# A change to a kernel

A Trainium2 kernel in raw Bass. Each change is traced through the code before it is run; then its result is given, and at the end why.

## The inputs

From the reference program:

~~~python
D_MODEL = 1024
BATCH = 1
SEQ = 128
DEPTH = 2
DEC_BATCH = 1
DEC_SEQ = 128
PAST_LEN = 128
GRID_W = 64
ROPE_BASE = 10000.0
HEAD_DIM = 64
A_HEADS = 6
A_KV_HEADS = 2
A_GROUP = A_HEADS // A_KV_HEADS
WINDOW = 128
WBLK = 128
B_HEADS = 4
NA_KH = 8
NA_KW = 16
C_HEADS = 6
C_Q_RANK = 256
C_KV_RANK = 128
C_NOPE = 64
C_ROPE = 32
C_V = 64
MIX_W = (A_HEADS + B_HEADS + C_HEADS) * HEAD_DIM
IN_WIDTHS = (A_HEADS * HEAD_DIM, A_KV_HEADS * HEAD_DIM, A_KV_HEADS * HEAD_DIM,
             B_HEADS * HEAD_DIM, B_HEADS * HEAD_DIM, B_HEADS * HEAD_DIM,
             C_Q_RANK, C_KV_RANK, C_ROPE)
IN_COLS = sum(IN_WIDTHS)
HEAD_SCALE = HEAD_DIM ** -0.5
C_SCALE = (C_NOPE + C_ROPE) ** -0.5
QBLK = 128
N_EXPERTS = 64
TOP_K = 6
MOE_GROUPS = 8
MOE_TOPK_GROUPS = 4
D_EXPERT = 256
D_SHARED = 256
ROUTED_SCALE = 2.5
MOE_BLK = 128
NEG = -1e30
EPS = 1e-6
kernel_name = "hybrid_dit_prefix_step"
~~~

The reference program's inputs, by name, type and shape:

~~~text
x_prompt: float32 [1, 128, 1024]
x_sample: float32 [1, 128, 1024]
cache_a_k: float32 [1, 2, 128, 2, 64]
cache_a_v: float32 [1, 2, 128, 2, 64]
cache_b_k: float32 [1, 2, 128, 4, 64]
cache_b_v: float32 [1, 2, 128, 4, 64]
cache_c_kv: float32 [1, 2, 128, 128]
cache_c_krope: float32 [1, 2, 128, 32]
c: float32 [1, 1024]
c_ctx: float32 [1024]
norm1_g: float32 [2, 1024]
norm2_g: float32 [2, 1024]
w_ada: float32 [2, 1024, 6144]
b_ada: float32 [2, 6144]
w_in: float32 [2, 1024, 1824]
a_sink: float32 [2, 6]
b_rpb: float32 [2, 4, 15, 31]
c_q_norm_g: float32 [2, 256]
c_w_uq: float32 [2, 256, 576]
c_kv_norm_g: float32 [2, 128]
c_w_ukv: float32 [2, 128, 768]
w_out: float32 [2, 1024, 1024]
router_w: float32 [2, 1024, 64]
router_bias: float32 [2, 64]
exp_w_gate: float32 [2, 64, 1024, 256]
exp_w_up: float32 [2, 64, 1024, 256]
exp_w_down: float32 [2, 64, 256, 1024]
sh_w_gate: float32 [2, 1024, 256]
sh_w_up: float32 [2, 1024, 256]
sh_w_down: float32 [2, 256, 1024]
final_norm_g: float32 [1024]
~~~

## The kernel

This version passes the check below. Parts that the changes do not touch are left out, as marked.

~~~python
from contextlib import ExitStack
import numpy as np
import concourse.bass as bass
from concourse import mybir
F32 = mybir.dt.float32
BF16 = mybir.dt.bfloat16
I32 = mybir.dt.int32
ALU = mybir.AluOpType
ACT = mybir.ActivationFunctionType
AX = mybir.AxisListType
P = 128
DEPTH, D, T = 2, 1024, 128
KD = D // P
NG = 2
# ... lines 15 to 21 left out
O_QA, O_KA, O_VA, O_QB, O_KB, O_VB, O_CQ, O_CKV, O_KR, IN_COLS = OFF
NZ = IN_COLS // 4
HEAD_SCALE = HD ** -0.5
C_SCALE = CD ** -0.5
# ... lines 26 to 29 left out
E, TOP_K, GROUPS, TOP_G, DE = 64, 6, 8, 4, 256
PER = E // GROUPS
ROUTED_SCALE = 2.5
XU = 32
NU = E + XU + 2
FEW = {"S": 1, "D": 2, "Q": 4}
# ... lines 36 to 39 left out
LOOP = 10
# ... lines 41 to 59 left out
    for i, (kind, u) in enumerate(ORDER):
# ... lines 61 to 73 left out
    place, before, holds = [], [], {}
# ... lines 75 to 127 left out
    for kind, u in ORDER:
# ... lines 129 to 133 left out
def backbone(nc, I, consts, skew, rows, O):
    y_prompt, y_sample, new_ak, new_av, new_bk, new_bv, new_ckv, new_kr = O
    ctx = ExitStack()
    with ctx:
# ... lines 138 to 151 left out
        def sem(name):
            return ctx.enter_context(nc.semaphore(name))
        ring_buf = sb("ring", [P, NSLOT * SLOT])
        ring = ring_buf[:].rearrange("p (q w) -> p q w", q=NSLOT)
        xt = sb("xt", [P, KD, NG * T])
# ... lines 157 to 161 left out
        h2 = attn[:, 0:NG * D].rearrange("p (t d) -> p t d", t=NG)
# ... lines 163 to 167 left out
        csilu = sb("csilu", [P, KD, 32])
        ada_sb = sb("ada_sb", [P, 512])
        ctanh = sb("ctanh", [P, NG, KD])
# ... lines 171 to 173 left out
        ms = sb("ms", [P, NG])
        parts = sb("parts", [P, NG, 2])
        rs = sb("rs", [P, NG])
        rdiag = sb("rdiag", [P, NG, T])
        shr = sb("shr", [P, NG * E])
# ... lines 179 to 187 left out
        st = sb("st", [P, 4])
# ... lines 189 to 218 left out
        lg = score_view([NG, E])
        mask = shr[:].rearrange("p (t e) -> p t e", t=NG)
# ... lines 221 to 233 left out
        inr = count_view([E], XU)
# ... lines 235 to 240 left out
        key = list_view([3], E)
        kdiag = list_view([E], E)
        cmpk = list_view([E], E)
        place = list_view([2], E)
        ohr = list_view([E], E)
# ... lines 246 to 256 left out
        sa = moe_view([512])
        ysb = moe_view([D])
        sht = moe_view([2, NG * T])
        shift_rows = kt_buf[:, KEYT * KH * T - NG * D:]
        x1g = kt_buf[:, 0:KD * NG * T].rearrange("p (c n) -> p c n", c=KD)
        last_gains = heads[:, 0:D]
        root = rdiag
# ... lines 264 to 266 left out
        ps = ctx.enter_context(nc.psum_tensor("ps", [P, 8, 512], F32))
        ident = tbl[:, C_ID:C_ID + P]
        xview = ps[:, 0:4, :].rearrange("p b (c n) -> p (b c) n", c=2)
# ... lines 270 to 295 left out
        s_const = sem("s_const")
        s_x = sem("s_x")
        s_vec, s_more_vec = sem("s_vec"), sem("s_more_vec")
        s_small, s_gain, s_router = sem("s_small"), sem("s_gain"), sem("s_router")
        s_skew, s_bias = sem("s_skew"), sem("s_bias")
        s_shift = sem("s_shift")
        s_ring = [sem(f"s_ring{q}") for q in range(NSLOT)]
# ... lines 303 to 322 stand in the diff
            p = PLACE_OF[n]
            return (behind[l] * SLOT // CHUNK + p) % RCH if p < RCH else p
        def last_use(n):
# ... lines 326 to 333 left out
        def down_of(c):
            return chunk(c).rearrange("p (k d) -> p k d", k=2)
# ... lines 336 to 342 left out
        def load_of(part, i, e):
            return LOADS.index((part, i, e))
# ... lines 345 to 400 left out
        def copy_set(eng, n, on_act):
            kind, i = head_sets[n]
            bank = (n + 2) % 6
            scale = 1.0
# ... lines 405 to 411 left out
            else:
                d, at = (P, i) if kind == "q" else (CD, PAIRS + i)
                scale = HEAD_SCALE if kind == "q" else C_SCALE
# ... lines 415 to 422 left out
        def _(sp):
# ... lines 424 to 469 left out
            for l in range(DEPTH):
                w_in, w_out = I["w_in"][l], I["w_out"][l]
                es = entries[l]
                for i, ent in enumerate(es):
# ... lines 474 to 485 left out
                    if i >= NSLOT:
                        before = es[i - NSLOT]
                        if before[0] == "ada":
                            sp.wait_ge(S["ada_mm"], ada_count(before))
                        elif before[0] == "in":
                            sp.wait_ge(S["win_mm"], NWIN * l + before[1] + 1)
                        elif before == ("opening", 2):
                            sp.wait_ge(S["half_mm"], 3)
                        elif before == ("opening", 3):
                            sp.wait_ge(S["half_mm"], 4)
                            sp.wait_ge(S["win_mm"], 2)
                        else:
                            sp.wait_ge(S["win_mm"], before[1])
# ... lines 499 to 521 left out
                        gain_loads(l)
                        attention_loads(l)
                        router_loads(l)
                def load(part, e, c, there):
# ... lines 526 to 534 stand in the diff
                    for g, name in enumerate(("sh_w_gate", "sh_w_up")):
                        sp.dma_start(sh_gate_up[:, g], I[name][l].rearrange("(k p) f -> p k f", p=P)
                                     ).then_inc(s_shared, 16)
                for n in range(AHEAD):
# ... lines 539 to 544 left out
                    if p in (0, 3):
                        before = es[p // 3 - NSLOT]
                        sp.wait_ge(S["ada_mm"] if before[0] == "ada" else S["win_mm"],
# ... lines 548 to 550 left out
                    if p == 6:
                        sp.wait_ge(S["y_mm"], KD * (l + 1))
                    if p == WIDE_C:
                        sp.wait_ge(S["ssq"], 2 * l + 1)
# ... lines 555 to 561 left out
                for i, (kind, u) in enumerate(ORDER):
# ... lines 563 to 579 left out
                    if i == DOWN_LOAD:
# ... lines 581 to 583 left out
                        sp.dma_start(sh_down, I["sh_w_down"][l].rearrange("(k p) d -> p k d", p=P)).then_inc(s_shared, 16)
                    ids = []
                    waited = None
                    for part in PARTS:
                        halved = part == "down" and i == STEPS - 1
                        n = load_of(part, i, 0)
                        for e in range(FEW[kind]):
                            if BEFORE[n + e] is not None:
# ... lines 592 to 594 left out
                                    settle()
                                    waited = (part_b, step_b)
                            c = chunk_of(l, n + e)
# ... lines 598 to 609 stand in the diff
                sp.dma_start(y_prompt[0][:, h * 512:(h + 1) * 512], wide[:, 0, h * 512:(h + 1) * 512]).then_inc(s_y, 16)
                sp.wait_ge(S["fin_a"], h + 1)
                sp.dma_start(y_sample[0][:, h * 512:(h + 1) * 512], wide[:, 1, h * 512:(h + 1) * 512]).then_inc(s_y, 16)
# ... lines 613 to 615 left out
        def _(pool):
            def bias_table(l):
                for h in range(B_H):
                    for r in range(3):
# ... lines 620 to 622 left out
                        src = I["b_rpb"][l, h, rr:rr + 1, :].to_broadcast([GRID_W, RPB_C])
# ... lines 624 to 626 left out
            pool.memset(csilu[:], 0.0).then_inc(s_set, 1)
# ... lines 628 to 631 left out
            pool.dma_start(vec_rows[V_N2:V_QG, 0, :], I["norm2_g"][0].rearrange("(r p) -> r p", p=P)).then_inc(s_more_vec, 16)
            pool.dma_start(vec_rows[V_B:V_N1, 1, :], I["b_ada"][1].rearrange("(r p) -> r p", p=P)).then_inc(s_more_vec, 16)
            pool.dma_start(vec_rows[V_N1:V_N2, 1, :], I["norm1_g"][1].rearrange("(r p) -> r p", p=P)).then_inc(s_more_vec, 16)
            pool.dma_start(vec_rows[V_N2:V_QG, 1, :], I["norm2_g"][1].rearrange("(r p) -> r p", p=P)).then_inc(s_more_vec, 16)
# ... lines 636 to 641 left out
            for l in range(DEPTH):
                pool.wait_ge(S["ms"], 2 * l + 1)
                pool.tensor_tensor(rs[:], ms[:], mhalf[:, 0:NG], ALU.pow).then_inc(S["rs"], 1)
                if l == 0:
                    pool.wait_ge(S["half_mm"], 4)
# ... lines 647 to 674 left out
                pool.tensor_tensor(rs[:], ms[:], mhalf[:, 0:NG], ALU.pow).then_inc(S["rs"], 1)
# ... lines 676 to 679 left out
            pool.tensor_tensor(rs[:], ms[:], mhalf[:, 0:NG], ALU.pow).then_inc(S["rs"], 1)
        @block.tensor
        def _(pe):
# ... lines 683 to 798 left out
            for l in range(DEPTH):
# ... lines 800 to 994 left out
                def norm2_of(k):
# ... lines 996 to 998 left out
                    if k == KD - 1:
                        pe.wait_ge(S["sq"], sq_before(2 * l + 2) + KD)
                        squares_of(KD - 1, 0).then_inc(S["ssq"], 1)
                    pe.wait_ge(S["x1g"], KD * l + k + 1)
# ... lines 1003 to 1005 left out
                    if k == KD - 1:
                        last.then_inc(S["logit"], 1)
                for c in range(KD):
                    if c >= 4:
                        pe.wait_ge(S["x1"], KD * l + c - 3)
                    if c == 0:
                        out_product(1, 0, 4)
                        pe.wait_ge(s_ring[slots[l][("out", 1)]], ring_count(l, ("out", 1)))
                        pe.wait_ge(S["ot_d"], 4 * l + 4)
# ... lines 1015 to 1018 left out
                for t in range(NG):
                    for c in range(KD):
                        pe.matmul(ps[:, 2 + 2 * t + c // 4, (c % 4) * P:(c % 4 + 1) * P], x1g[:, c, t * T:(t + 1) * T],
                                  ident, start=(c % 4 == 0), stop=False, is_transpose=True, skip_group_check=True)
                pe.wait_ge(s_shift, 32 * (l + 1))
                for t in range(NG):
                    pe.wait_ge(S["root"], 2 * l + t + 1)
                    for h in range(2):
                        last = pe.matmul(ps[:, 2 + 2 * t + h, :], root[:, t, :],
                                         shift_rows.rearrange("p (c g n) -> p g c n", c=KD, g=NG)[:, t, 4 * h:4 * h + 4, :],
                                         start=False, stop=True, skip_group_check=True)
                    last.then_inc(S["h2_s"], 1)
                unread(1, 1, 1)
                pe.wait_ge(S["mask"], l + 1)
                pe.matmul(ps[:, 6, 0:E], tbl[:, C_UP:C_UP + P], mask[:, 0, :], start=True, stop=True)
                pe.matmul(ps[:, 6, E:2 * E], tbl[:, C_UP:C_UP + P], mask[:, 1, :], start=True, stop=False)
                pe.matmul(ps[:, 6, E:2 * E], ones[:], mask[:, 0, :], start=False, stop=True)\
                    .then_inc(S["pos_mm"], 1)
                for i in range(NG):
# ... lines 1038 to 1050 stand in the diff
                        last = pe.transpose(ps[0:E, 6, i * T:(i + 1) * T], src, ident)
                    last.then_inc(S["exp_t"], 1)
                def slots_by_unit():
                    pe.wait_ge(S["exp_c"], l + 1)
                    for i in range(4):
                        last = pe.matmul(ps[:, 7, i * E:(i + 1) * E], by_expert[:, i * T:(i + 1) * T], ohr[:],
                                         start=True, stop=True)
                    last.then_inc(S["unit_mm"], 1)
                def shared_gate_up(t):
                    pe.wait_ge(s_shared, 48 * l + 48)
                    pe.wait_ge(S["htn"], l + 1)
# ... lines 1062 to 1065 left out
                def shared_by_feature():
                    for c in range(2):
                        last = pe.transpose(ps[:, 7, c * T:(c + 1) * T], act_[:, 1, c * P:(c + 1) * P], ident)
# ... lines 1069 to 1075 left out
                def count_units():
                    pe.wait_ge(S["nb"], l + 1)
                    pe.matmul(ps[0:XU, 7, 128:128 + 2 * E], nbb[:, 0:XU], tbl[0:E, C_CUM:C_CUM + 2 * E],
                              start=True, stop=True).then_inc(S["cum_mm"], 1)
                def units_by_expert():
                    pe.wait_ge(S["inr"], l + 1)
                    pe.transpose(ps[0:E, 7, 0:XU], inr[:], ident[0:XU, 0:XU]).then_inc(S["one_t"], 1)
# ... lines 1083 to 1090 left out
                def gather(G):
                    pe.wait_ge(S["sel"], G + 1)
                    yield
                    for b in range(2):
                        for c in range(4 * b, 4 * b + 4):
                            for t in range(NG):
                                last = pe.matmul(ps[:, 4 + b, (c % 4) * P:(c % 4 + 1) * P],
                                                 h2[:, t, c * P:(c + 1) * P], pick[:, t, :],
                                                 start=(t == 0), stop=(t == NG - 1))
                        last.then_inc(S["ga" if b == 0 else "gb"], 1)
# ... lines 1101 to 1106 stand in the diff
                                n = load_of(part, i, e)
# ... lines 1108 to 1123 stand in the diff
                    for part, signal, b in (("gate", "gl", 6), ("up", "gu", 7)):
                        if end and b == 7:
                            add_step_before()
                            for _ in range(WARM_LAST):
                                pe.matmul(ps[:, 7, :], ident, tbl[:, 0:512], start=True, stop=True)
# ... lines 1129 to 1138 left out
                        if b == 7 and i == PLAN + 1:
                            pe.wait_ge(S["inr"], l + 1)
# ... lines 1141 to 1144 left out
                        for k in range(KD):
                            if k == 4 and b == 6 and i == 0:
                                pe.wait_ge(S["xgb"], G + 1)
# ... lines 1148 to 1151 left out
                        last.then_inc(S[signal], 1)
                    if i and not end:
# ... lines 1154 to 1156 left out
                    if not end:
                        g = gather(G + 1)
                        next(g)
                        next(g)
                    pe.wait_ge(S["sw"], G + 1)
                    pe.wait_ge(S["a"], J + 1)
                    for t in range(NG):
                        pe.transpose(ps[:, 7, t * T:(t + 1) * T], pickw[:, t, :], ident)
                    for c in range(2):
                        last = pe.transpose(ps[:, 7, 256 + c * P:256 + (c + 1) * P], act_[:, 0, c:DE:2], ident)
                    last.then_inc(S["tt"], 1)
                    if i == 0:
                        slots_by_expert()
                    if not end:
# ... lines 1171 to 1191 stand in the diff
                            count_units()
                        if b == 0 and i == PLAN + 1:
                            units_by_expert()
                        if b == 0 and i == PLAN + 2:
                            slots_beyond()
                        if b == 0 and i == SHARED[0] - 1:
# ... lines 1198 to 1205 stand in the diff
                next(g)
                next(g)
                order_experts()
# ... lines 1209 to 1218 left out
                pe.wait_ge(S["xga"], done + (LOOP + l + 1))
                pe.wait_ge(S["xgb"], done + (LOOP + l + 1))
                pe.wait_ge(S["ya"], done + LOOP)
                pe.wait_ge(S["yb"], done + LOOP)
# ... lines 1223 to 1227 left out
            for i in range(4):
                pe.wait_ge(S["x2"], 4 * (DEPTH - 1) + i + 1)
# ... lines 1230 to 1233 left out
                last.then_inc(S["x2_t"], 1)
        @block.scalar
        def _(act):
# ... lines 1237 to 1241 left out
            def squares(stream, at):
                for i in range(4):
                    act.wait_ge(stream, at + i + 1)
                    act.activation(wide[:].rearrange("p a b -> p (a b)")[:, i * 512:(i + 1) * 512],
                                   xt[:].rearrange("p a b -> p (a b)")[:, i * 512:(i + 1) * 512],
                                   ACT.Square).then_inc(S["sq"], 1)
            act.dma_start(ident, consts[:, C_ID:C_ID + P]).then_inc(s_const, 16)
            act.dma_start(vec_rows[V_C:V_C + KD, 0, :], I["c_ctx"].rearrange("(r p) -> r p", p=P)).then_inc(s_const, 16)
            act.dma_start(vec_rows[V_C + KD:V_B, 0, :], I["c"][0].rearrange("(r p) -> r p", p=P)).then_inc(s_const, 16)
            act.dma_start(vec_rows[V_B:V_N1, 0, :], I["b_ada"][0].rearrange("(r p) -> r p", p=P)).then_inc(s_vec, 16)
# ... lines 1252 to 1262 stand in the diff
            act.dma_start(tbl[:, 0:C_ID], consts[:, 0:C_ID]).then_inc(s_const, 16)
            act.dma_start(tbl[:, C_ID + P:], consts[:, C_ID + P:]).then_inc(s_const, 16)
            done = xdone = 0
            for l in range(DEPTH):
                mod = modl[:, l]
                if l:
                    squares(S["x2"], 4 * (l - 1))
                act.wait_ge(S["hn"], 2 * l + 1)
                act.wait_ge(S["mod"], 2 * l + 1)
                for c in range(4, KD):
                    for g in range(NG):
                        last = act.activation(ht[:, c, g * T:(g + 1) * T], ht[:, c, g * T:(g + 1) * T], ACT.Identity,
                                              scale=gs1[:, c, g:g + 1], bias=mod[:, c, g:g + 1])
                last.then_inc(S["ht_a"], 1)
                act.wait_ge(S["zl_mm"], l + 1)
                for t in range(NG):
                    act.activation(wide[:, t, 0:CQ], ps[:, 4 * t + 3, O_CQ - 3 * NZ:O_CKV - 3 * NZ], ACT.Square,
                                   accum_out=st[:, t:t + 1])
# ... lines 1281 to 1283 left out
                for t in range(NG):
                    act.wait_ge(S["z_mm"] if t == 0 else S["win_mm"], l + 1 if t == 0 else NWIN * (l + 1))
                    act.activation(z[:, t, NZ:2 * NZ], ps[:, 4 * t + 1, 0:NZ], ACT.Copy).then_inc(S["z_a"], 1)
# ... lines 1287 to 1316 left out
                def key_copy(n):
                    act.wait_ge(S["p_t"], NSG * l + n + 1)
                    if n >= 2:
                        act.wait_ge(S["pv"], NPAIR * l + n // 2)
                    act.activation(pt[:, n % 2, :], ps[:, P_BANK[n % 2], :], ACT.Copy).then_inc(S["pt_c"], 1)
                probs(0)
                for n in range(NSG):
                    if n + 1 < NSG:
                        probs(n + 1)
                    if n == 0:
                        act.wait_ge(S["row_t"], l + 1)
                        act.activation(row16, ps[0:16, 6, 0:P], ACT.Copy)
                        for g in range(NG):
                            last = act.activation(row2[:, g * E:(g + 1) * E], ps[0:NG, 6, P:P + E], ACT.Copy,
                                                  scale=ident[0:NG, g:g + 1])
                        last.then_inc(S["row_c"], 1)
                    key_copy(n)
                for c in range(KD):
                    act.wait_ge(S["x1"], KD * l + c + 1)
                    o = (c % 4) * 256
# ... lines 1337 to 1343 stand in the diff
                act.wait_ge(s_out, 96 * (l + 1))
                for t in range(NG):
                    act.wait_ge(S["h2_s"], 2 * l + t + 1)
                    act.activation(h2[:, t, :].rearrange("p (b c a) -> p c a b", b=KD, c=KD),
                                   ps[:, 2 + 2 * t:4 + 2 * t, :].rearrange("p h (c a b) -> p (h c) a b", c=KD // 2, b=KD),
                                   ACT.Copy, scale=rs[:, t:t + 1]).then_inc(S["h2"], 1)
                def copy_second(G):
                    act.wait_ge(S["gb"], G + 1)
                    act.activation(xg[:, 4:8, :].rearrange("p a b -> p (a b)"), ps[:, 5, :], ACT.Copy)\
                        .then_inc(S["xgb"], 1)
                def step(J, G, shared=None, end=False):
                    act.wait_ge(S["gl"], J + 1)
                    if shared is not None:
                        act.wait_ge(S["sh_a"], 2 * l + shared + 1)
                    act.activation(th[:], ps[:, 6, 0:DE], ACT.Tanh, scale=0.5).then_inc(S["th"], 1)
                    act.wait_ge(S["tt"], J + 1)
                    act.activation(sa[:], ps[:, 7, :], ACT.Copy).then_inc(S["sa"], 1)
                    if not end:
                        copy_second(G + 1)
                    if shared is not None:
                        act.wait_ge(S["sh_t"], 2 * l + shared + 1)
# ... lines 1365 to 1370 stand in the diff
                def shared_tanh(t):
                    act.wait_ge(S["sh_mm"], 2 * l + t + 1)
                    act.activation(th[:], ps[:, 7, 0:DE], ACT.Tanh, scale=0.5).then_inc(S["sh_th"], 1)
# ... lines 1374 to 1389 left out
                step(done + (STEPS - 1), done + (STEPS + l), end=True)
                done = done + STEPS
            for h in range(2):
# ... lines 1393 to 1399 stand in the diff
                act.activation(wide[:, 1, h * 512:(h + 1) * 512], wide[:, 1, h * 512:(h + 1) * 512], ACT.Copy,
                               scale=rs[:, 1:2]).then_inc(S["fin_a"], 1)
        @block.vector
        def _(dve):
# ... lines 1404 to 1408 left out
            def mean_square(n, b):
                dve.wait_ge(S["ssq"], n - 1)
                dve.tensor_scalar(ms[:], ps[:, b, 0:4].rearrange("p (g c) -> p g c", g=NG)[:, :, 0], 1.0 / D, EPS,
                                  ALU.mult, ALU.add).then_inc(S["ms"], 1)
            def diagonals(n):
                dve.wait_ge(S["rs"], n)
                for g in range(NG):
                    last = dve.tensor_scalar(rdiag[:, g, :], ident, rs[:, g:g + 1], None, ALU.mult)
                last.then_inc(S["rdiag"], 1)
            def shape(chunks, gs, shift, mod):
                for c in chunks:
                    for g in range(NG):
                        last = dve.tensor_scalar(ht[:, c, g * T:(g + 1) * T], ht[:, c, g * T:(g + 1) * T],
                                                 gs[:, c, g:g + 1], mod[:, shift + c, g:g + 1], ALU.mult, ALU.add)
                return last
# ... lines 1424 to 1437 stand in the diff
            diagonals(1)
            dve.wait_ge(S["open_t"], COLS_TURNED)
            then(dve.tensor_copy(colsl[:], ps[:, 4, 0:DEPTH * P].rearrange("p (l r) -> p l r", l=DEPTH)[:, :, 0:V_ROWS]))
            dve.wait_ge(S["rs_mm"], 1)
            dve.wait_ge(S["xt_c"], 2)
            normed(0, 4, 5)
            normed(4, KD, 5).then_inc(S["hn"], 1)
            def split_modulation(h):
                dve.wait_ge(S["half_mm"], 2 * h + 2)
                dve.tensor_copy(ada_sb[:, h * 256:(h + 1) * 256], ps[:, 7, h * 256:(h + 1) * 256]).then_inc(S["half_d"], 1)
                dve.wait_ge(S["open_t"], HALVES_TURNED + h)
                for s in range(2):
                    lo = KD * s + 4 * h
                    last = dve.tensor_tensor(modl[:, 0, lo:lo + 4, :].rearrange("p (q j) g -> p j q g", q=2),
                                             ps[:, 6, h * 256:(h + 1) * 256].rearrange("p (j q r) -> p j q r", j=2, q=4)
                                             [:, :, 2 * s:2 * s + 2, 0:NG],
                                             colsl[:, 0, V_B + lo:V_B + lo + 4].rearrange("p (q j) -> p j q", q=2)
                                             .unsqueeze(3).to_broadcast([P, 2, 2, NG]), ALU.add)
                last.then_inc(S["half_d"], 1)
                dve.wait_ge(S["half_d"], 2 * h + 2)
# ... lines 1458 to 1465 left out
            split_modulation(1).then_inc(S["mod"], 1)
            def ada_copy(n):
                dve.wait_ge(S["ada_mm"], 3 * (n + 1))
                if n == ada_first[1]:
                    dve.tensor_tensor(ada_sb[:], ps[:, 7, :], ada_sb[:], ALU.add).then_inc(S["ada_c"], 1)
                else:
                    dve.tensor_copy(ada_sb[:], ps[:, 7, :]).then_inc(S["ada_c"], 1)
            def ada_add(n):
                al, third = (ada_late[0] + ada_late[1])[n]
                dve.wait_ge(S["ada_t"], n + 1)
                lo = 16 * third
# ... lines 1477 to 1486 left out
            for l in range(DEPTH):
                mod, cols = modl[:, l], colsl[:, l]
# ... lines 1489 to 1498 left out
                    dve.tensor_copy(ada_sb[:], ps[:, 7, :]).then_inc(S["ada_c"], 1)
# ... lines 1500 to 1506 left out
                def move_z(t, n):
# ... lines 1508 to 1510 left out
                    lo = O_KA if n == 0 else n * NZ
# ... lines 1512 to 1611 left out
                        dve.tensor_copy(shr[:], ps[:, 6, 2 * P:3 * P]).then_inc(S["shr"], 1)
# ... lines 1613 to 1625 left out
                dve.wait_ge(S["ada_add"], ada_first[l] + len(ada_late[l]))
                gains(l, gs2, 32, V_N2)
                for c in range(KD):
                    dve.wait_ge(S["y_mm"], KD * l + c + 1)
# ... lines 1630 to 1634 left out
                    last.then_inc(S["x1"], 1)
                    dve.wait_ge(S["x1"], KD * l + c + 1)
                    for g in range(NG):
                        last = dve.tensor_scalar(x1g[:, c, g * T:(g + 1) * T], xt[:, c, g * T:(g + 1) * T],
                                                 gs2[:, c, g:g + 1], None, ALU.mult)
                    last.then_inc(S["x1g"], 1)
                    if 1 <= c < KD - 1:
                        dve.wait_ge(S["sq"], (KD + 4) * l + c + 1)
                        if c > 1:
                            dve.wait_ge(S["acc"], (KD - 2) * l + c - 1)
                        o = (c % 4) * 256
                        dve.tensor_tensor(wide[:, 0, 0:256], wide[:, 0, 0:256], wide[:, c // 4, o:o + 256], ALU.add)\
                            .then_inc(S["acc"], 1)
                mean_square(2 * l + 2, 0)
                dve.wait_ge(S["rs"], 2 * l + 2)
                dve.wait_ge(S["shr"], l + 1)
                dve.wait_ge(S["logit"], l + 1)
                for t in range(NG):
                    last = dve.scalar_tensor_tensor(lg[:, t, :], ps[:, 1, t * E:(t + 1) * E], rs[:, t:t + 1],
# ... lines 1654 to 1660 stand in the diff
                    for g in range(GROUPS):
                        last = dve.max(top8[:, t, g, :], selv[:, t, g * PER:(g + 1) * PER])
                then(last)
# ... lines 1664 to 1683 left out
                dve.tensor_scalar(mask[:], repl[:], 2.0 * NEG, None, ALU.is_lt).then_inc(S["mask"], 1)
                dve.wait_ge(S["mask"], l + 1)
# ... lines 1686 to 1694 left out
                dve.wait_ge(S["pos_mm"], l + 1)
# ... lines 1696 to 1708 left out
                def weigh(kind, u, G):
                    few, w = FEW[kind], SLOTS[kind]
                    at = wu[:, :, bass.ds(u, few)] if not isinstance(u, int) else wu[:, :, u:u + few]
                    dve.wait_ge(S["sel"], G + 1)
# ... lines 1713 to 1719 left out
                                             ALU.mult, ALU.mult)
                then(last)
                dve.wait_ge(S["cnt_mm"], l + 1)
# ... lines 1723 to 1744 stand in the diff
                then(dve.tensor_scalar(cnt[:], tbl[0:E, C_OVER:C_OVER + 4], cap_e[:, 1:2], None, ALU.is_lt))
                then(dve.tensor_reduce(key[:, 1:2], cnt[:], AX.X, ALU.add))
                dve.tensor_scalar(nbb[:], ones[0:E, :], key[:, 1:2], None, ALU.mult).then_inc(S["nb"], 1)
                def slots_by_expert():
                    dve.wait_ge(S["exp_t"], l + 1)
                    dve.tensor_copy(by_expert[:], ps[0:E, 6, :]).then_inc(S["exp_c"], 1)
                def slots_by_unit():
                    dve.wait_ge(S["unit_mm"], l + 1)
# ... lines 1753 to 1755 left out
                    dve.wait_ge(S["exp_c"], l + 1)
                    dve.tensor_scalar(beyond[:], by_expert[:, 0:2 * T], cap_e[:, 0:1], None, ALU.subtract)
                    dve.wait_ge(S["units"], l + 1)
                def count_units():
                    dve.wait_ge(S["cum_mm"], l + 1)
# ... lines 1761 to 1771 left out
                    dve.tensor_scalar(diag[:, 0:XU], ident[0:XU, 0:XU], uv[:, 2:3], None, ALU.mult)
                    dve.tensor_scalar(diag[:, XU:2 * XU], ident[0:XU, 0:XU], uv[:, 3:4], None, ALU.mult)\
                        .then_inc(S["inr"], 1)
# ... lines 1775 to 1782 left out
                def slots_beyond():
# ... lines 1784 to 1786 left out
                        dve.tensor_tensor(posu[:, t, E:E + XU], ps[:, 7, 256 + t * XU:256 + (t + 1) * XU],
                                          urow[:, 0:XU], ALU.subtract)
                        dve.tensor_copy(wu[:, t, E:E + XU], ps[:, 7, 256 + (2 + t) * XU:256 + (3 + t) * XU])
# ... lines 1790 to 1795 stand in the diff
                        dve.wait_ge(S["sw"], G + 1)
                        choose(kind, u)
                    dve.wait_ge(S["th"], J + 1)
                    dve.scalar_tensor_tensor(a1[:], th[:], 1.0, ps[:, 6, 0:DE], ALU.add, ALU.mult).then_inc(S["cval"], 1)
                    dve.wait_ge(S["cval"], J + 1)
                    dve.wait_ge(S["gu"], J + 1)
                    dve.tensor_tensor(act_[:, 0, :], a1[:], ps[:, 7, 0:DE], ALU.mult).then_inc(S["a"], 1)
                    if kind is not None:
                        copy_first(G + 1)
                    dve.wait_ge(S["tt"], J + 1)
                    if kind is not None:
                        weigh(kind, u, G + 1)
# ... lines 1808 to 1813 stand in the diff
                    if i == PLAN:
                        count_units()
                    if i == PLAN + 1:
# ... lines 1817 to 1820 left out
                    if i == SHARED[0] - 1:
                        dve.wait_ge(S["rs_mm"], 2 * l + 2)
# ... lines 1823 to 1825 left out
                        shape(range(KD), gs2, 24, mod).then_inc(S["htn"], 1)
# ... lines 1827 to 1834 left out
                G = done + (LOOP + l + 1)
                dve.wait_ge(S["gb"], G)
                dve.wait_ge(S["sw"], G)
                choose(*ORDER[LOOP])
                weigh(*ORDER[LOOP], G)
                copy_first(G)
                for i in range(LOOP, STEPS - 1):
# ... lines 1842 to 1866 stand in the diff
            dve.wait_ge(S["rs"], 2 * DEPTH + 1)
            dve.wait_ge(S["x2g"], 4)
            for h in range(2):
                dve.tensor_scalar(wide[:, 0, h * 512:(h + 1) * 512], wide[:, 0, h * 512:(h + 1) * 512], rs[:, 0:1], None,
                                  ALU.mult).then_inc(S["x2g"], 1)
_INS = ["x_prompt", "x_sample", "cache_a_k", "cache_a_v", "cache_b_k", "cache_b_v", "cache_c_kv", "cache_c_krope",
        "c", "c_ctx", "norm1_g", "norm2_g", "w_ada", "b_ada", "w_in", "a_sink", "b_rpb", "c_q_norm_g", "c_w_uq",
        "c_kv_norm_g", "c_w_ukv", "w_out", "router_w", "router_bias", "exp_w_gate", "exp_w_up", "exp_w_down",
# ... lines 1875 to 1894 left out
~~~

## The check

Each version is built for the chip and then run in the instruction-level simulator with its race detector on. The run must end, and the outputs must be finite and agree with the reference within bounds. A version can fail by a data race, a semaphore race, a deadlock, NaN or inf, wrong values, a read of memory that it has not written, or a refusal by the build. The simulator fills memory that was never written with NaN and refuses most reads of bytes that still belong to an earlier tile. The race detector takes semaphore waits and drains, with what follows from them, as order. Queue order serves between TensorE's matmuls and transposes, except in the row-tile case below; on another engine it does not order a compute instruction's write after an earlier compute instruction's read, whatever the distance. It also counts as data races, when nothing orders them, two engines on one PSUM bank and 32-partition quadrant, reads included; two matmuls from different row tiles of one tiling mode into one bank and quadrant; and two Pool instructions in which different Q7 cores both read or both write the same 16 partitions, the cores being counted from each operand's start partition. A wait on an engine's compute instruction covers its earlier compute instructions. Most reads of SBUF or PSUM bytes last written under another tensor's name are refused, padding included.

## Change 1, to the kernel above

~~~diff
--- before.py
+++ after.py
@@ -303,20 +303,21 @@
         s_chunk = [sem(f"s_chunk{c}") for c in range(NCH + ONCE)]
         s_open = {ent: s_chunk[j] for j, ent in enumerate(opening)}
         s_xload = {part: sem(f"s_x_{part}") for part in PARTS}
-        s_shared, s_last = sem("s_shared"), sem("s_last")
+        s_shared = sem("s_shared")
+        s_last = [sem("s_last_half"), sem("s_last_third_quarter")]
         s_out, s_y = sem("s_out"), sem("s_y")
         s_sp = sem("s_sp")
         s_set = sem("s_set")
         s_dve, s_act = sem("s_dve"), sem("s_act")
-        names = ("open_t", "xt_c", "ctanh", "csilu", "half_mm", "half_d", "first_sq", "ada_mm", "ada_c", "ada_t", "ada_add", "win_mm", "mod", "sq", "ssq", "ms", "zl_mm", "rs", "rdiag", "rs_mm",
+        names = ("open_t", "xt_c", "tanh", "csilu", "half_mm", "half_d", "ada_mm", "ada_c", "ada_t", "ada_add", "win_mm", "mod", "sq", "ssq", "ms", "zl_mm", "rs", "rdiag", "rs_mm",
                  "hn", "ht_d", "ht_a", "z_mm", "z_d", "z_a", "stat_d", "stat_a", "stat_r", "lat_d", "kcq_t",
                  "kcq_c", "qkv_mm", "qc_c", "v_mm", "v_c", "kn_mm", "kn_c", "rope", "qk_t", "qk_d", "qk_a", "s_mm", "nmax", "prob", "norm", "p_t", "pt_c",
-                 "pv", "ot_d", "y_mm", "x1", "x1g", "root", "h2_s", "h2", "acc", "row_t", "row_c", "shr_mm", "shr", "logit", "lg", "rtanh",
-                 "mask", "pos_mm", "cnt_mm", "key", "key_mm", "ohr", "exp_t", "exp_c", "xid_mm", "unit_mm", "nb", "cum_mm", "inr",
+                 "pv", "ot_d", "y_mm", "x1", "x1g", "root", "h2_s", "h2", "acc", "row_t", "row_c", "shr_mm", "shr", "logit", "lg",
+                 "mask", "pos_mm", "cnt_mm", "listed", "list_mm", "exp_t", "exp_c", "unit_mm", "nb", "cum_mm", "inr",
                  "one_t", "oneh", "ext_mm", "plan", "more", "units", "sh_mm",
                  "sh_th", "sh_a", "sh_t", "sht_c", "sel", "sw", "ga", "gb", "xga", "xgb", "gl", "gu", "th", "a",
-                 "tt", "sa", "y0", "y1", "ya", "yb", "added", "x2",
-                 "htn", "x2_t", "x2_sq", "x2g", "fin_a", "cval")
+                 "tt", "sa", "y0", "y1", "ya", "yb", "y_third", "yc", "yd", "added", "x2",
+                 "htn", "x2_t", "sq_t", "x2g", "fin_a", "cval")
         S = {n: sem("s_" + n) for n in names}
         block = ctx.enter_context(nc.Block())
         def chunk_of(l, n):
@@ -526,9 +527,9 @@
                     sp.dma_start(chunk(c),
                                  I["exp_w_" + part][l, e, :, :].rearrange("(p k) n -> p (k n)", p=P)
                                  ).then_inc(there, 16)
-                def load_half(e, c, h, there):
-                    sp.dma_start(down_of(c)[:, :, h * 512:(h + 1) * 512],
-                                 I["exp_w_down"][l, e, :, h * 512:(h + 1) * 512].rearrange("(p k) n -> p k n", p=P)
+                def load_columns(e, c, lo, hi, there):
+                    sp.dma_start(down_of(c)[:, :, lo:hi],
+                                 I["exp_w_down"][l, e, :, lo:hi].rearrange("(p k) n -> p k n", p=P)
                                  ).then_inc(there, 16)
                 def attention_done():
                     sp.wait_ge(S["pv"], NPAIR * (l + 1))
@@ -598,12 +599,14 @@
                             if part == "gate":
                                 ids.append(sp.value_load(xexp[0:1, u + e:u + e + 1], min_val=0, max_val=E - 1))
                             if halved:
-                                load_half(ids[e], c, 0, s_last)
+                                load_columns(ids[e], c, 0, 512, s_last[0])
                             else:
                                 load(part, ids[e], c, s_chunk[c])
                         if halved:
                             for e in range(FEW[kind]):
-                                load_half(ids[e], chunk_of(l, n + e), 1, s_chunk[chunk_of(l, n + e)])
+                                load_columns(ids[e], chunk_of(l, n + e), 512, 768, s_last[1])
+                            for e in range(FEW[kind]):
+                                load_columns(ids[e], chunk_of(l, n + e), 768, 1024, s_chunk[chunk_of(l, n + e)])
                 done = done + STEPS
             for h in range(2):
                 sp.wait_ge(S["x2g"], 4 + h + 1)
@@ -1038,13 +1041,13 @@
                     last = pe.matmul(ps[0:E, 7, 0:2], mask[:, i, :], ones[:, 0:2], start=(i == 0), stop=(i == 1))
                 last.then_inc(S["cnt_mm"], 1)
                 def order_experts():
-                    pe.wait_ge(S["key"], l + 1)
+                    pe.wait_ge(S["listed"], 2 * l + 1)
                     pe.matmul(ps[0:E, 7, 64:128], ones[0:E, 0:E], kdiag[:], start=True, stop=True)\
-                        .then_inc(S["key_mm"], 1)
+                        .then_inc(S["list_mm"], 1)
                 def list_experts():
-                    pe.wait_ge(S["ohr"], l + 1)
+                    pe.wait_ge(S["listed"], 2 * l + 2)
                     pe.matmul(ps[0:1, 7, 128:128 + E], tbl[0:E, C_PART:C_PART + 1], ohr[:], start=True, stop=True)\
-                        .then_inc(S["xid_mm"], 1)
+                        .then_inc(S["list_mm"], 1)
                 def slots_by_expert():
                     for i in range(4):
                         src = (pos1 if i < 2 else we)[:, i % 2, :]
@@ -1101,6 +1104,7 @@
                         yield
                 def step(J, G, kind, i, extra=None, end=False):
                     w = SLOTS[kind]
+                    end_adds = False
                     def wait_for(part):
                         if extra is None:
                             for e in range(FEW[kind]):
@@ -1108,16 +1112,25 @@
                                 pe.wait_ge(s_chunk[chunk_of(l, n)], landed(l, n))
                         else:
                             pe.wait_ge(s_xload[part], (extra + 1) * 32)
-                    def add(b, of, signal=False):
-                        pe.wait_ge(S["ya" if b == 0 else "yb"], of)
-                        for c in range(4 * b, 4 * b + 4):
+                    def add(c0, c1):
+                        for c in range(c0, c1):
                             last = pe.matmul(xview[:, c, :], ysb[:, c * P:(c + 1) * P], sa[:, 0:NG * T],
                                              start=(i == 1 and c % 2 == 0), stop=True, skip_group_check=True)
-                            if signal and c % 2 == 1:
+                            if end_adds and c % 2 == 1:
                                 last.then_inc(S["added"], 1)
                     def add_step_before():
-                        add(0, J)
-                        add(1, J)
+                        pe.wait_ge(S["ya"], J)
+                        add(0, 4)
+                        pe.wait_ge(S["yb"], J)
+                        add(4, 8)
+                    def down_columns(b, lo, hi):
+                        for k in range(2):
+                            for e in range(FEW[kind]):
+                                last = pe.matmul(ps[w * e:w * (e + 1), b, 0:hi - lo],
+                                                 sa[:, 256 + k * P + w * e:256 + k * P + w * (e + 1)],
+                                                 down_of(chunk_of(l, load_of("down", i, e)))[:, k, lo:hi],
+                                                 start=(k == 0), stop=(k == 1))
+                        return last
                     pe.wait_ge(S["xga"], G + 1)
                     if i:
                         pe.wait_ge(S["xgb"], G + 1)
@@ -1171,21 +1184,27 @@
                         next(g)
                     pe.wait_ge(S["sa"], J + 1)
                     if end:
-                        pe.wait_ge(s_last, 16 * FEW[kind] * (l + 1))
-                    else:
+                        end_adds = True
+                        pe.wait_ge(s_last[0], 16 * FEW[kind] * (l + 1))
+                        down_columns(4, 0, 256)
+                        down_columns(5, 256, 512).then_inc(S["y0"], 1)
+                        pe.wait_ge(S["ya"], J + 1)
+                        add(0, 2)
+                        pe.wait_ge(S["yb"], J + 1)
+                        add(2, 4)
+                        pe.wait_ge(s_last[1], 16 * FEW[kind] * (l + 1))
+                        down_columns(6, 512, 768).then_inc(S["y_third"], 1)
                         wait_for("down")
+                        down_columns(7, 768, 1024).then_inc(S["y1"], 1)
+                        pe.wait_ge(S["yc"], l + 1)
+                        add(4, 6)
+                        pe.wait_ge(S["yd"], l + 1)
+                        add(6, 8)
+                        return
+                    wait_for("down")
                     for b in range(2):
-                        if not end:
-                            pe.wait_ge(S["xga" if b == 0 else "xgb"], G + 2)
-                        if end and b == 1:
-                            wait_for("down")
-                        for k in range(2):
-                            for e in range(FEW[kind]):
-                                last = pe.matmul(ps[w * e:w * (e + 1), 4 + b, :],
-                                                 sa[:, 256 + k * P + w * e:256 + k * P + w * (e + 1)],
-                                                 down_of(chunk_of(l, load_of("down", i, e)))[:, k, b * 512:(b + 1) * 512],
-                                                 start=(k == 0), stop=(k == 1))
-                        last.then_inc(S["y0" if b == 0 else "y1"], 1)
+                        pe.wait_ge(S["xga" if b == 0 else "xgb"], G + 2)
+                        down_columns(4 + b, b * 512, (b + 1) * 512).then_inc(S["y0" if b == 0 else "y1"], 1)
                         if b == 0 and i == 0:
                             slots_by_unit()
                         if b == 0 and i == PLAN:
@@ -1198,8 +1217,6 @@
                             spread(2 * l + 2, 7)
                         if b == 0 and i in SHARED[0:2]:
                             shared_by_feature()
-                        if end:
-                            add(b, J + 1, signal=True)
                 unread(1, 1, 3)
                 pe.wait_ge(S["h2"], 2 * l + 2)
                 g = gather(done + l)
@@ -1252,11 +1269,11 @@
             act.dma_start(vec_rows[V_N1:V_N2, 0, :], I["norm1_g"][0].rearrange("(r p) -> r p", p=P)).then_inc(s_vec, 16)
             act.wait_ge(S["open_t"], VEC_TURNED)
             act.activation(ctanh[:].rearrange("p a b -> p (a b)"), ps[:, 6, 0:V_B], ACT.Tanh,
-                           scale=0.5).then_inc(S["ctanh"], 1)
+                           scale=0.5).then_inc(S["tanh"], 1)
             act.wait_ge(s_x, 32)
             for t in range(NG):
                 act.activation(ht[:].rearrange("p a b -> p (a b)")[:, t * D:(t + 1) * D], wide[:, t, :], ACT.Square,
-                               accum_out=st[:, t:t + 1]).then_inc(S["first_sq"], 1)
+                               accum_out=st[:, t:t + 1]).then_inc(S["sq_t"], 1)
             act.wait_ge(S["open_t"], X_TURNED + 1)
             act.activation(xt[:, 4:8, :], xview[:, 4:8, :], ACT.Copy).then_inc(S["xt_c"], 1)
             act.wait_ge(S["half_mm"], 3)
@@ -1337,7 +1354,7 @@
                     act.activation(wide[:, c // 4, o:o + 256], xt[:, c, :], ACT.Square).then_inc(S["sq"], 1)
                 act.wait_ge(S["lg"], 2 * l + 1)
                 act.activation(score[:].rearrange("p a b -> p (a b)"), lg[:].rearrange("p a b -> p (a b)"), ACT.Tanh,
-                               scale=0.5).then_inc(S["rtanh"], 1)
+                               scale=0.5).then_inc(S["tanh"], 1)
                 act.wait_ge(S["lg"], 2 * l + 2)
                 for t in range(NG):
                     act.activation(root[:, t, :], ident, ACT.Copy, scale=root_c[:, t:t + 1]).then_inc(S["root"], 1)
@@ -1365,6 +1382,12 @@
                         act.activation(sht[:, :, shared * T:(shared + 1) * T],
                                        ps[:, 7, 0:2 * T].rearrange("p (c n) -> p c n", c=2), ACT.Copy)\
                             .then_inc(S["sht_c"], 1)
+                    if end:
+                        act.wait_ge(S["y0"], J + 1)
+                        act.activation(ysb[:, 256:512], ps[:, 5, 0:256], ACT.Copy).then_inc(S["yb"], 1)
+                        act.wait_ge(S["y_third"], l + 1)
+                        act.activation(ysb[:, 512:768], ps[:, 6, 0:256], ACT.Copy).then_inc(S["yc"], 1)
+                        return
                     act.wait_ge(S["y1"], J + 1)
                     act.activation(ysb[:, 512:1024], ps[:, 5, :], ACT.Copy).then_inc(S["yb"], 1)
                 copy_second(done + l)
@@ -1393,7 +1416,7 @@
                 act.wait_ge(S["x2_t"], 2 * h + 2)
                 for t in range(NG):
                     act.activation(ht[:, 4 * h + 2 * t:4 * h + 2 * t + 2, :].rearrange("p a b -> p (a b)"),
-                                   ps[:, 4 + 2 * t + h, :], ACT.Square, accum_out=parts[:, t, h:h + 1])                        .then_inc(S["x2_sq"], 1)
+                                   ps[:, 4 + 2 * t + h, :], ACT.Square, accum_out=parts[:, t, h:h + 1])                        .then_inc(S["sq_t"], 1)
             act.wait_ge(S["rs"], 2 * DEPTH + 1)
             for h in range(2):
                 act.wait_ge(S["x2g"], 2 * h + 2)
@@ -1424,14 +1447,14 @@
             def normed(c0, c1, b):
                 rsb = ps[:, b, 256:512].unsqueeze(1).to_broadcast([P, c1 - c0, NG * T])
                 return dve.tensor_tensor(ht[:, c0:c1, :], xt[:, c0:c1, :], rsb, ALU.mult)
-            dve.wait_ge(S["ctanh"], 1)
+            dve.wait_ge(S["tanh"], 1)
             dve.wait_ge(s_set, 5)
             then(dve.scalar_tensor_tensor(ctanh[:].rearrange("p a b -> p (a b)"),
                                           ctanh[:].rearrange("p a b -> p (a b)"), 1.0,
                                           ps[:, 6, 0:V_B], ALU.add, ALU.mult))
             dve.tensor_scalar(csilu[:, :, 0:NG].rearrange("p k g -> p g k"), ctanh[:], 0.5, None, ALU.mult)\
                 .then_inc(S["csilu"], 1)
-            dve.wait_ge(S["first_sq"], 2)
+            dve.wait_ge(S["sq_t"], 2)
             dve.tensor_scalar(ms[:], st[:, 0:NG], 1.0 / D, EPS, ALU.mult, ALU.add).then_inc(S["ms"], 1)
             dve.wait_ge(S["open_t"], X_TURNED)
             dve.tensor_copy(xt[:, 0:4, :], xview[:, 0:4, :]).then_inc(S["xt_c"], 1)
@@ -1654,7 +1677,7 @@
                                                     shr[:, t * E:(t + 1) * E], ALU.mult, ALU.add)
                 last.then_inc(S["lg"], 1)
                 dve.tensor_tensor(root_c[:], ms[:], rs[:], ALU.mult).then_inc(S["lg"], 1)
-                dve.wait_ge(S["rtanh"], l + 1)
+                dve.wait_ge(S["tanh"], l + 2)
                 then(dve.tensor_scalar(score[:], score[:], 0.5, 0.5, ALU.mult, ALU.add))
                 then(dve.tensor_tensor(selv[:], score[:], rbias[:].unsqueeze(1).to_broadcast([P, NG, E]), ALU.add))
                 for t in range(NG):
@@ -1723,22 +1746,22 @@
                 dve.tensor_copy(key[:, 2:3], ps[0:E, 7, 0:1])
                 then(dve.tensor_scalar(key[:, 0:1], ps[0:E, 7, 0:1], float(E), tbl[0:E, C_KEY:C_KEY + 1],
                                        ALU.mult, ALU.add))
-                dve.tensor_scalar(kdiag[:], ident[0:E, 0:E], key[:, 0:1], None, ALU.mult).then_inc(S["key"], 1)
+                dve.tensor_scalar(kdiag[:], ident[0:E, 0:E], key[:, 0:1], None, ALU.mult).then_inc(S["listed"], 1)
                 dve.tensor_copy(wu[:, :, 0:STATIC], we[:, :, 0:STATIC])
-                dve.wait_ge(S["key_mm"], l + 1)
+                dve.wait_ge(S["list_mm"], 2 * l + 1)
                 then(dve.tensor_scalar(cmpk[:], ps[0:E, 7, 64:128], key[:, 0:1], None, ALU.is_gt))
                 then(dve.tensor_reduce(place[:, 0:1], cmpk[:], AX.X, ALU.add))
                 then(dve.tensor_scalar(place[:, 1:2], place[:, 0:1], 1.0, None, ALU.add))
                 dve.tensor_scalar(ohr[:], tbl[0:E, C_PLACE:C_PLACE + E], place[:, 1:2], None, ALU.is_equal)\
-                    .then_inc(S["ohr"], 1)
+                    .then_inc(S["listed"], 1)
                 def copy_first(G):
                     dve.wait_ge(S["ga"], G + 1)
                     dve.tensor_copy(xg[:, 0:4, :].rearrange("p a b -> p (a b)"), ps[:, 4, :]).then_inc(S["xga"], 1)
                 copy_first(done + l)
-                dve.wait_ge(S["xid_mm"], l + 1)
+                dve.wait_ge(S["list_mm"], 2 * l + 2)
                 dve.tensor_copy(xexp[:, 0:E], ps[0:1, 7, 128:128 + E]).then_inc(S["plan"], 1)
                 weigh(*ORDER[0], done + l)
-                dve.wait_ge(S["ohr"], l + 1)
+                dve.wait_ge(S["listed"], 2 * l + 2)
                 then(dve.tensor_tensor(cmpk[:], ohr[:], tbl[0:E, C_CAP:C_CAP + E], ALU.mult))
                 then(dve.tensor_reduce(cap_e[:, 0:1], cmpk[:], AX.X, ALU.add))
                 then(dve.tensor_tensor(cap_e[:, 1:2], key[:, 2:3], cap_e[:, 0:1], ALU.subtract))
@@ -1790,6 +1813,16 @@
                     dve.memset(posu[:, :, E + XU:NU], 0.0)
                     dve.memset(wu[:, :, E + XU:NU], 0.0)
                     dve.tensor_copy(xexp[:, E:E + XU], urow[0:1, XU:2 * XU]).then_inc(S["more"], 1)
+                def add_result(chunks):
+                    for c in chunks:
+                        if c % 2 == 0:
+                            dve.wait_ge(S["added"], 4 * l + c // 2 + 1)
+                        for g in range(NG):
+                            last = dve.scalar_tensor_tensor(xt[:, c, g * T:(g + 1) * T], xview[:, c, g * T:(g + 1) * T],
+                                                            mod[:, 40 + c, g:g + 1], xt[:, c, g * T:(g + 1) * T],
+                                                            ALU.mult, ALU.add)
+                        if c % 2 == 1:
+                            last.then_inc(S["x2"], 1)
                 def step(J, G, i, kind=None, u=None):
                     if kind is not None:
                         dve.wait_ge(S["gb"], G + 1)
@@ -1808,6 +1841,13 @@
                     if i == 0:
                         slots_by_expert()
                     dve.wait_ge(S["y0"], J + 1)
+                    if kind is None:
+                        dve.tensor_copy(ysb[:, 0:256], ps[:, 4, 0:256]).then_inc(S["ya"], 1)
+                        add_result(range(4))
+                        dve.wait_ge(S["y1"], J + 1)
+                        dve.tensor_copy(ysb[:, 768:1024], ps[:, 7, 0:256]).then_inc(S["yd"], 1)
+                        add_result(range(4, KD))
+                        return
                     dve.tensor_copy(ysb[:, 0:512], ps[:, 4, :]).then_inc(S["ya"], 1)
                     if i == 0:
                         slots_by_unit()
@@ -1842,25 +1882,16 @@
                     step(done + i, done + (i + l + 1), i, *ORDER[i + 1])
                 step(done + (STEPS - 1), done + (STEPS + l), STEPS - 1)
                 done = done + STEPS
-                for c in range(KD):
-                    if c % 2 == 0:
-                        dve.wait_ge(S["added"], 4 * l + c // 2 + 1)
-                    for g in range(NG):
-                        last = dve.scalar_tensor_tensor(xt[:, c, g * T:(g + 1) * T], xview[:, c, g * T:(g + 1) * T],
-                                                        mod[:, 40 + c, g:g + 1], xt[:, c, g * T:(g + 1) * T],
-                                                        ALU.mult, ALU.add)
-                    if c % 2 == 1:
-                        last.then_inc(S["x2"], 1)
                 dve.wait_ge(S["x2"], 4 * l + 4)
             dve.wait_ge(s_more_vec, 16 * 7)
             def last_gain(t, h):
-                dve.wait_ge(S["x2_sq"], 2 * h + t + 1)
+                dve.wait_ge(S["sq_t"], NG + 2 * h + t + 1)
                 dve.tensor_tensor(wide[:, t, h * 512:(h + 1) * 512], ps[:, 4 + 2 * t + h, :],
                                   last_gains[:, h * 512:(h + 1) * 512], ALU.mult).then_inc(S["x2g"], 1)
             last_gain(0, 0)
             last_gain(1, 0)
             last_gain(0, 1)
-            dve.wait_ge(S["x2_sq"], 4)
+            dve.wait_ge(S["sq_t"], NG + 4)
             then(dve.tensor_reduce(ms[:], parts[:], AX.X, ALU.add))
             dve.tensor_scalar(ms[:], ms[:], 1.0 / D, EPS, ALU.mult, ALU.add).then_inc(S["ms"], 1)
             last_gain(1, 1)
~~~

### Trace

1. The diff, hunk by hunk.
 - Semaphores: `s_last` becomes a list of two. `ctanh`/`rtanh` become `tanh`, `first_sq`/`x2_sq` become `sq_t`, `key`/`ohr` become `listed`, and `key_mm`/`xid_mm` become `list_mm`. New: `y_third`, `yc`, `yd`.
 - SP: `load_half` becomes `load_columns`. The last step's down chunk arrives as 0:512, 512:768, 768:1024.
 - PE lists: `order_experts` and `list_experts` use `listed` and `list_mm`.
 - PE step: `add(c0, c1)`, `end_adds` and `down_columns`. The end step writes banks 4, 5, 6, 7, 256 columns each.
 - ACT: renamed signals. The end step copies bank 5 to `ysb` 256:512 and bank 6 to 512:768.
 - DVE: renamed waits, `add_result`, and end copies of bank 4 to `ysb` 0:256 and bank 7 to 768:1024. The residual loop moves into the step.

2. Semaphore total. Removed names: ctanh, first_sq, rtanh, key, key_mm, ohr, xid_mm, x2_sq, eight. Added: tanh, sq_t, listed, list_mm, y_third, yc, yd, seven, plus one more `s_last`. The total is unchanged, and the limit is no nearer.

3. Can a merged count be met by the wrong increment?
 - `tanh`: ACT gives 1 in the opening, then one per layer. DVE waits 1, then `l + 2`: 2 and 3. The layer's increment follows `lg`, which DVE sends after its opening wait.
 - `sq_t`: ACT gives 2 in the opening and 4 at the end. `last_gain` waits `NG + 2h + t + 1`: (0,0) 3, (1,0) 4, (0,1) 5, then 6. ACT's order is h outer, t inner, so value 5 is h=1, t=0, as needed. All four increments come from one in-order queue.
 - `listed`: DVE gives 2l+1 at `kdiag` and 2l+2 at `ohr`. PE waits 1 then 2, then 3 then 4. The second increment lies behind `list_mm` 2l+1, which PE sends after the first wait.
 - `list_mm`: PE gives 2l+1 and 2l+2, and DVE waits on those in order.
 Each merged count has one incrementing engine, in the order of its waits.

4. SP loads. First loop: columns 0:512 of each expert into `s_last[0]`, 16 each, after the `BEFORE` waits for that chunk. Then 512:768 into `s_last[1]`, then 768:1024 into the chunk's own semaphore. A chunk still receives 16 on `s_chunk` for this load, so `landed(l, n)` agrees. PE waits `16 * FEW[kind] * (l + 1)` on each `s_last`, the full sum, as the Trainium skill's DMA page requires (only the complete increment means the data has landed). Could layer 1's increments meet layer 0's wait? The reload of a chunk depends on its last use; the settling lines are left out. PE issues both `s_last` waits before the `y1` matmul, and that matmul is now the last reader of the chunk. A wait on the last use therefore covers every read.

5. PE closures. `end_adds` is False when `add_step_before()` runs at `b == 7`, so those adds send no `added`. It is set True after `sa`, and the closure reads the step's own variable. Adds (0,2), (2,4), (4,6), (6,8) then send at c = 1, 3, 5, 7: four per layer. DVE waits `4 * l + c // 2 + 1`: 1, 2, 3, 4 in layer 0 and 5 to 8 in layer 1. The counts match.

6. Are banks 4 and 5 free when the end down product starts? Their last use was the step before: its down result, copied with `ya` and `yb`. `add_step_before` waits both at J earlier in this step, so yes. `down_columns(4, 0, 256)` writes bank 4, columns 0:256; `down_columns(5, 256, 512)` writes bank 5, columns 0:256 and sends `y0`. Matmuls finish in program order, so `y0` covers bank 4 too. Each has `start` on k=0 and accumulates on k=1 on the partitions of its expert, as before.

7. Bank 6 held the gate product. Its readers are ACT's `th` tanh and DVE's `a1`. DVE waits `th` before `a1` and `cval` before `act_`, which sends `a`. PE waits `S["a"], J + 1` before the `tt` transposes, and the new bank 6 write comes later. Bank 7 held the up product, read by the same `a` instruction, then the `tt` transposes, read by ACT's `sa` copy. PE waits `sa` J+1. Does DVE read bank 7 after `tt` here? For `kind is None` its only later read of bank 7 in the step is the `yd` copy of the new product, after `y1`. Both banks are free.

8. The end order by hand.
 - PE: `y0`, wait `ya`, add 0-1 (bank 0), wait `yb`, add 2-3 (bank 1), `s_last[1]`, bank 6 with `y_third`, chunk wait, bank 7 with `y1`, wait `yc`, add 4-5 (bank 2), wait `yd`, add 6-7 (bank 3).
 - ACT: `y0`, copy bank 5, `yb`, wait `y_third`, copy bank 6, `yc`.
 - DVE: `y0`, copy bank 4, `ya`, residual 0-3 on `added` 1 and 2, wait `y1`, copy bank 7, `yd`, residual 4-7.
 Could DVE sitting in `add_result(range(4))` block PE? It needs `added` 2, which needs only `ya` (already sent) and `yb` (ACT, from `y0`). After that PE reaches `y1` on DMA alone. No cycle exists.

9. Simultaneous bank use. DVE reads bank 0 while PE adds into bank 1, because `added` is sent at each bank's second chunk. ACT reads bank 6 while PE writes 7, and DVE reads 7 while PE writes 2. The `yc` and `yd` waits also stop PE leaving the step before those reads end, so the next layer's use of 6 and 7 is covered. The skill's PSUM page makes the same bank and quadrant the hazard, and none is shared.

10. `ysb`. The old contents are read by `add_step_before`, on PE before `y0`. Each of the four writes waits `y0`, `y_third` or `y1`, later on that queue. Each add waits the signal of its own 256 columns: chunks 0-1 `ya`, 2-3 `yb`, 4-5 `yc`, 6-7 `yd`. All 1024 columns are written before they are read. `ya`, `yb`, `y0` and `y1` still rise once per step, so the `done + LOOP` counts hold.

11. The removed ACT wait on `y1`. In layer 1 ACT goes from `yc` to `squares(S["x2"], 0)`, which writes `wide` while PE may still read `sa` for bank 7. The declarations of `wide` and of the scratch view are left out. Formerly `squares` could already overlap the later adds' reads of `ysb` and `sa`, and nothing printed makes them share bytes. Its `xt` input is gated chunk pair by chunk pair by `x2`, sent after the residual's last write. ACT's further work waits `hn`, behind `x2` 4l+4.

12. `kind is None` on DVE: is it used anywhere but the end? Another such step would skip `copy_first`, and PE's wait on `xga` G+2 would then starve, so only the last call has it. The early returns skip branches for particular small `i`; ACT's end call has no `shared`.

13. Forecast. The riskiest new access is the down product into bank 7 right after ACT has read the whole bank; `pe.wait_ge(S["sa"], J + 1)` closes it, and `yc`/`yd` close the reads that follow. The remaining doubt lies in left-out aliasing and settling lines. The version should pass.

Verdict before the run: it passes the check (chance of passing: 88 in 100).

### Result

The version passed the check. It also gave the right result on a Trainium2 chip.

## Why change 1 passed

A near version failed with a data race:

~~~text
PsumBankConflict: PSUM bank conflict (core 0): Activation READ(ps) and the earlier DVE READ(ps) both use PSUM bank 4, partitions 0-31, and nothing orders them: the earlier instruction is DVE instruction #423 and engine Activation is only synchronized with DVE instructions through #422.
Prior Instruction I-10668 : DVE TensorCopy wait:S[s_y0]>=R[DVE_tmp_10635] out=[dt.float32@kt_buf_set+3072:[[4608, 128], [1, 256]]] in=[dt.float32@ps_set+2048:[[4096, 128], [1, 256]]]  update:S[s_ya]++1
[cut]
~~~

From that version to this one (the hunks that bear on the fault; one other is left out):

~~~diff
--- before.py
+++ after.py
@@ -1117,5 +1117,5 @@
                             last = pe.matmul(xview[:, c, :], ysb[:, c * P:(c + 1) * P], sa[:, 0:NG * T],
                                              start=(i == 1 and c % 2 == 0), stop=True, skip_group_check=True)
-                            if end_adds:
+                            if end_adds and c % 2 == 1:
                                 last.then_inc(S["added"], 1)
                     def add_step_before():
@@ -1127,7 +1127,7 @@
                         for k in range(2):
                             for e in range(FEW[kind]):
-                                last = pe.matmul(ps[w * e:w * (e + 1), 4 + b, lo:hi],
+                                last = pe.matmul(ps[w * e:w * (e + 1), b, 0:hi - lo],
                                                  sa[:, 256 + k * P + w * e:256 + k * P + w * (e + 1)],
-                                                 down_of(chunk_of(l, load_of("down", i, e)))[:, k, b * 512 + lo:b * 512 + hi],
+                                                 down_of(chunk_of(l, load_of("down", i, e)))[:, k, lo:hi],
                                                  start=(k == 0), stop=(k == 1))
                         return last
@@ -1187,5 +1187,6 @@
                         end_adds = True
                         pe.wait_ge(s_last[0], 16 * FEW[kind] * (l + 1))
-                        down_columns(0, 0, 512).then_inc(S["y0"], 1)
+                        down_columns(4, 0, 256)
+                        down_columns(5, 256, 512).then_inc(S["y0"], 1)
                         pe.wait_ge(S["ya"], J + 1)
                         add(0, 2)
@@ -1193,7 +1194,7 @@
                         add(2, 4)
                         pe.wait_ge(s_last[1], 16 * FEW[kind] * (l + 1))
-                        down_columns(1, 0, 256).then_inc(S["y_third"], 1)
+                        down_columns(6, 512, 768).then_inc(S["y_third"], 1)
                         wait_for("down")
-                        down_columns(1, 256, 512).then_inc(S["y1"], 1)
+                        down_columns(7, 768, 1024).then_inc(S["y1"], 1)
                         pe.wait_ge(S["yc"], l + 1)
                         add(4, 6)
@@ -1384,7 +1385,7 @@
                     if end:
                         act.wait_ge(S["y0"], J + 1)
-                        act.activation(ysb[:, 256:512], ps[:, 4, 256:512], ACT.Copy).then_inc(S["yb"], 1)
+                        act.activation(ysb[:, 256:512], ps[:, 5, 0:256], ACT.Copy).then_inc(S["yb"], 1)
                         act.wait_ge(S["y_third"], l + 1)
-                        act.activation(ysb[:, 512:768], ps[:, 5, 0:256], ACT.Copy).then_inc(S["yc"], 1)
+                        act.activation(ysb[:, 512:768], ps[:, 6, 0:256], ACT.Copy).then_inc(S["yc"], 1)
                         return
                     act.wait_ge(S["y1"], J + 1)
@@ -1815,5 +1816,6 @@
                 def add_result(chunks):
                     for c in chunks:
-                        dve.wait_ge(S["added"], KD * l + c + 1)
+                        if c % 2 == 0:
+                            dve.wait_ge(S["added"], 4 * l + c // 2 + 1)
                         for g in range(NG):
                             last = dve.scalar_tensor_tensor(xt[:, c, g * T:(g + 1) * T], xview[:, c, g * T:(g + 1) * T],
@@ -1844,5 +1846,5 @@
                         add_result(range(4))
                         dve.wait_ge(S["y1"], J + 1)
-                        dve.tensor_copy(ysb[:, 768:1024], ps[:, 5, 256:512]).then_inc(S["yd"], 1)
+                        dve.tensor_copy(ysb[:, 768:1024], ps[:, 7, 0:256]).then_inc(S["yd"], 1)
                         add_result(range(4, KD))
                         return
~~~

The place most easily broken is the last step's split copy: `y0` releases ACT and DVE together. This version sends `down_columns(4, 0, 256)` and `down_columns(5, 256, 512)` to separate banks, so DVE copies `ps[:, 4, 0:256]` while ACT copies `ps[:, 5, 0:256]`.

The near version made one product with `down_columns(0, 0, 512)` into bank 4. ACT read `ps[:, 4, 256:512]` while DVE read columns 0:256. Both waited only on `y0`, and nothing ordered them. The message names bank 4 and the DVE TensorCopy that updates `s_ya`. ACT's instruction is not printed; it is likely the copy to `ysb[:, 256:512]`. Disjoint columns do not help. The Trainium skill's PSUM page makes bank and 32-partition quadrant the unit and counts reads against reads; the message agrees.

The same rule touches two other differences, whose failure was not run. The near version filled `ps[:, 5, 256:512]` while ACT could be reading `ps[:, 5, 0:256]`; banks 6 and 7 now separate these. It also sent `added` per chunk, so DVE could read a bank while PE added that bank's second chunk. `if end_adds and c % 2 == 1` now signals only when both chunks are in.

The trace in hindsight. The forecast was right. Steps 8 and 9 decided it: step 8 gives DVE bank 4 and ACT bank 5 after `y0`, and step 9 applies the bank and quadrant rule. Step 9's examples omit that 4/5 pair, which is the one the near run broke, so it is covered only by "none is shared". The semaphore total recounts: eight names removed, seven added, one more `s_last`. Step 4 rested on left-out settling lines and step 11 on left-out declarations of `wide` and the scratch view. The pass answers both doubts for the simulator; the correct result on the chip is a separate observation.

To carry over. When one PSUM copy is split between two engines released by the same signal, check that each half has its own bank, because disjoint columns of one bank still conflict even when both engines only read. Check too that a finer completion signal does not let a reader into a bank the PE is still writing.
